# A change to a kernel

A Trainium2 kernel in raw Bass. Each change is traced through the code before it is run; then its result is given, and at the end why.

## The inputs

From the reference program:

~~~python
D_MODEL = 1024
BATCH = 1
SEQ = 512
DEPTH = 2
DEC_BATCH = 1
DEC_SEQ = 256
PAST_LEN = 128
HEAD_DIM = 64
N_ATT_HEADS = 8
N_KV_HEADS = 2
ATT_WIDTH = N_ATT_HEADS * HEAD_DIM
KV_WIDTH = N_KV_HEADS * HEAD_DIM
WINDOW = 128
BLOCK = 128
ROT_DIM = HEAD_DIM // 4
ROPE_THETA = 500000.0
MLSTM_WIDTH = D_MODEL - ATT_WIDTH
N_MLSTM_HEADS = 4
MLSTM_HEAD_DIM = MLSTM_WIDTH // N_MLSTM_HEADS
CHUNK = 128
CONV_WIDTH = 3
MIX_WIDTH = ATT_WIDTH + MLSTM_WIDTH
OFF_AQ = 0
OFF_AK = OFF_AQ + ATT_WIDTH
OFF_AV = OFF_AK + KV_WIDTH
OFF_MQ = OFF_AV + KV_WIDTH
OFF_MK = OFF_MQ + MLSTM_WIDTH
OFF_MV = OFF_MK + MLSTM_WIDTH
OFF_MO = OFF_MV + MLSTM_WIDTH
OFF_G = OFF_MO + MLSTM_WIDTH
N_GATE_COLS = 4 * N_MLSTM_HEADS
IN_WIDTH = OFF_G + N_GATE_COLS
N_MEM = 256
N_X_HEADS = 4
X_HEAD_DIM = D_MODEL // N_X_HEADS
N_EXPERTS = 16
N_GROUPS = 4
EXPERTS_PER_GROUP = N_EXPERTS // N_GROUPS
TOP_K = 2
D_FF_EXPERT = 512
MOE_BLOCK = 128
ALPHA = (2.0 * DEPTH) ** 0.25
BETA = (8.0 * DEPTH) ** -0.25
~~~

The reference program's inputs, by name, type and shape:

~~~text
x_prompt: float32 [1, 512, 1024]
x_sample: float32 [1, 256, 1024]
mem_prompt: float32 [1, 256, 1024]
mem_sample: float32 [1, 256, 1024]
w_in: float32 [2, 1024, 2832]
gate_bias: float32 [2, 16]
conv_w: float32 [2, 3, 1024]
conv_b: float32 [2, 1024]
attn_sink: float32 [2, 8]
attn_norm_g: float32 [2, 512]
mlstm_norm_g: float32 [2, 512]
w_out: float32 [2, 1024, 1024]
ln1_g: float32 [2, 1024]
ln1_b: float32 [2, 1024]
wq_mem: float32 [2, 1024, 1024]
wkv_mem: float32 [2, 1024, 2048]
wo_mem: float32 [2, 1024, 1024]
ln2_g: float32 [2, 1024]
ln2_b: float32 [2, 1024]
router_w: float32 [1024, 16]
router_bias: float32 [16]
w_gate: float32 [2, 16, 1024, 512]
w_up: float32 [2, 16, 1024, 512]
w_down: float32 [2, 16, 512, 1024]
ln3_g: float32 [2, 1024]
ln3_b: float32 [2, 1024]
~~~

## The kernel

This version passes the check below. Parts that the changes do not touch are left out, as marked.

~~~python
from contextlib import ExitStack
import numpy as np
import concourse.bass as bass
from concourse import mybir
F32 = mybir.dt.float32
F32R = mybir.dt.float32r
I32 = mybir.dt.int32
U32 = mybir.dt.uint32
ALU = mybir.AluOpType
ACT = mybir.ActivationFunctionType
AX = mybir.AxisListType
P = 128
DEPTH = 2
D = 1024
KD = D // P
SEQS = (512, 256)
T = sum(SEQS)
NC = T // P
# ... lines 19 to 25 left out
ATT = NH * HD
# ... lines 27 to 30 left out
HALF = ROT // 2
# ... lines 32 to 37 left out
XD = D // XH
NE = 16
GROUPS = 4
# ... lines 41 to 47 stand in the diff
FAR = 1.0e6
C_ID, C_STRICT, C_ONES, C_MASK = 0, 128, 256, 384
# ... lines 50 to 53 left out
C_FWD = C_SIN + NC * HALF
# ... lines 55 to 61 stand in the diff
SW_DIR = 1280
# ... lines 63 to 66 left out
Z_S, Z_PT = 0, GRP * 384
# ... lines 68 to 74 stand in the diff
    c[:, C_ONES:C_ONES + P] = 1.0
    c[:, C_MASK:C_MASK + P] = np.where(p[None, :] >= p[:, None], 0.0, NEG)
    c[:, C_MASK + 2 * P:C_MASK + 3 * P] = np.where(p[None, :] <= p[:, None], 0.0, NEG)
# ... lines 78 to 81 left out
    for ch in range(NC):
# ... lines 83 to 85 left out
        c[:, C_SIN + ch * HALF:C_SIN + (ch + 1) * HALF] = np.sin(ang)
    c[0:4, C_FWD] = 1.0
    c[4:8, C_BWD] = 1.0
# ... lines 89 to 94 stand in the diff
          + [("v", c) for c in range(NC)] + [("o", c) for c in range(NC)])
# ... lines 96 to 99 left out
OUT_ORDER = ([("yt", c, 1) for c in range(4)] + [("wo", 0, 0), ("wo", 0, 1)] + [("yt", c, 1) for c in (4, 5)]
             + [("wo", c, h) for c in (1, 2) for h in range(2)] + [("mt", k) for k in range(KD)]
# ... lines 102 to 110 stand in the diff
    s = SEQ_OF[c]
    lo, hi = max(c - 1, BASE[s]), min(c + 1, BASE[s] + CHUNKS[s] - 1)
    return lo, hi - lo + 1, (lo - c + 1) * P
def tile_plan():
    place, used, turn = {}, [0] * 8, {}
    def add(key, banks):
        b = banks[turn.get(banks, 0) % len(banks)]
        turn[banks] = turn.get(banks, 0) + 1
        place[key] = (b, used[b])
        used[b] += 1
# ... lines 121 to 158 left out
    for key in OUT_ORDER:
        add(key, every)
    for keys in QUARTERS:
        for key in keys:
# ... lines 163 to 171 left out
    for i in range(12):
# ... lines 173 to 175 left out
        if i % 4 == 3:
            for m in range(4):
                add(("ox", i // 4, m), (3, 4))
            if i // 4:
                for c in (2 * (i // 4) - 2, 2 * (i // 4) - 1):
# ... lines 181 to 188 stand in the diff
            add(("xn", c, h), every)
    return place, before_experts
# ... lines 191 to 198 left out
UNIT = {name: n for n, (name, _) in enumerate(UNITS)}
AHEAD = SLOTS
assert DEPTH == 2 and [name for name, _ in UNITS[:AHEAD]] == ["kvg", "q", "mk"]
def build_program(nc, x_prompt, x_sample, mem_prompt, mem_sample, w_in, gate_bias, conv_w, conv_b, attn_sink,
# ... lines 203 to 210 stand in the diff
        def sem(name):
            s = ctx.enter_context(nc.semaphore(name))
            return s
        layer_sems = []
        def lsem(name):
            s = sem(name)
            layer_sems.append(s)
            return s
# ... lines 219 to 226 left out
        xT = xt_t[:, :].rearrange("p (k t) -> p k t", k=KD)
# ... lines 228 to 233 left out
        rrow = sb("running_max_rows", T)
        cst = sb("constants", C_ALL)
# ... lines 236 to 240 left out
        rw_t = sb("router_weights", KD * NE)
        rbias = sb("router_bias_rows", NE)
        zn = sb("z_by_token", NC * 8)
# ... lines 244 to 249 stand in the diff
        one = cst[:, C_ONE:C_ONE + 1]
        def unit_view(name, cols, k=KD):
            s = UNIT[name] % SLOTS
            return ring[:, s * 4096:s * 4096 + k * cols].rearrange("p (k n) -> p k n", k=k)
# ... lines 254 to 284 left out
        xb = xt_t[:, 0:1024]
# ... lines 286 to 290 left out
        zero_rows = y[:, NC - 1, ATT:D]
        r_at = [0]
        def rt(n, dt=F32):
            a = y_t[:, r_at[0]:r_at[0] + n]
# ... lines 295 to 310 stand in the diff
        router_loaded = sem("router_loaded")
        ahead = [sem(f"unit_loaded_ahead{n}") for n in range(AHEAD)]
        start_turned = sem("x_turned")
        start_left = sem("x_left_taken")
        start_right = sem("x_right_taken")
        zeros_made = sem("zeros_made")
        zeros_stored = sem("zeros_stored")
# ... lines 318 to 347 left out
        x_ready = lsem("x_ready")
# ... lines 349 to 357 stand in the diff
        d_loaded = lsem("down_weights_loaded")
        xT_filled = lsem("block_xT_filled")
# ... lines 360 to 381 left out
        def tile_filled(eng, key):
            b, use = TILES[key]
            eng.wait_ge(filled[b], use + 1)
        def tile_drained(eng, key):
            b, use = TILES[key]
            eng.wait_ge(drained[b], use + 1)
        def bank_of(key):
            return banks[TILES[key][0]]
        def drain_sem(key):
            return drained[TILES[key][0]]
# ... lines 392 to 409 left out
        X_PARTS = ((0, 2), (2, 2), (4, 2))
# ... lines 411 to 417 stand in the diff
                load_ahead(sp, 0)
                sp.dma_start(rw_t[:, :].rearrange("p (k e) -> p k e", k=KD),
                             router_w.rearrange("(k p) e -> p k e", p=P)).then_inc(router_loaded, 16)
                sp.dma_start(rbias[:, :], router_bias.partition_broadcast(P)).then_inc(router_loaded, 16)
# ... lines 422 to 449 left out
        with nc.Fori(0, DEPTH) as l:
            with nc.Block() as block:
                @block.sync
                def _(sp):
# ... lines 454 to 469 left out
                    for n, (name, last) in enumerate(UNITS[AHEAD:], AHEAD):
                        load_unit(name, last, n)
# ... lines 472 to 497 stand in the diff
                    with sp.If(l < DEPTH - 1):
                        sp.wait_ge(ln_gained, 2)
                        sp.wait_ge(g_filled, n_blocks + 1)
                        sp.wait_ge(u_filled, n_blocks + 1)
                        sp.wait_ge(y_filled, 2 * n_blocks + 1)
# ... lines 503 to 509 left out
                def _(pool):
                    nc.gpsimd.memset(va[:, :, :, MD:MD + 1], 1.0).then_inc(ones_made, 1)
                    m = 0
                    for g, (h, s) in enumerate(ML_GROUPS):
                        for sc in range(CHUNKS[s]):
                            for d in range(2):
                                pool.wait_ge(d_exp, m + 1)
                                diag = dec[:, m // 2 % 2, d, 0:P] if d == 0 else dec[:, m // 2 % 2, d, sc * P:(sc + 1) * P]
                                sign = 1 if d == 0 else -1
# ... lines 519 to 533 stand in the diff
                    for c in range(NC):
# ... lines 535 to 541 stand in the diff
                        nc.gpsimd.tensor_tensor(x[:, c, :], x[:, c, :], lnb, ALU.add).then_inc(x_out, 1)
                @block.scalar
                def _(act):
                    steps = [0]
                    def step(ins):
                        steps[0] += 1
                        ins.then_inc(act_done, 1)
                        act.wait_ge(act_done, steps[0])
                    signals = {}
                    def own(sem_):
                        signals[sem_.name] = signals.get(sem_.name, 0) + 1
                        act.wait_ge(sem_, signals[sem_.name])
# ... lines 554 to 593 left out
                    def stream_tile(key):
# ... lines 595 to 603 left out
                        elif key[0] == "v":
                            tile_filled(act, key)
                            nc.scalar.activation(va[:, key[1], :, 0:MD], bank_of(key)[:, :].rearrange("p (h d) -> p h d", h=MH),
                                                 ACT.Copy).then_inc(drain_sem(key), 1)
                            tile_drained(act, key)
# ... lines 609 to 615 stand in the diff
# ... lines 616 to 657 left out
                            tile_drained(act, ("rb", g, 0))
                            tile_drained(act, ("rb", g, 1))
# ... lines 660 to 781 left out
                    nc.scalar.activation(xpt[:, 2 * hp:2 * hp + 2, :, P:2 * P],
                                         bank_of(key)[:, :].rearrange("p (h m t) -> p h m t", h=2, m=MC),
                                         ACT.Copy).then_inc(drain_sem(key), 1)
# ... lines 785 to 798 stand in the diff
                    load_ln(2, ln3_g, ln3_b)
                    act.wait_ge(ids_ready, 1)
                    n_blocks = act.value_load(r_nbi[0:1, 0:1], min_val=1, max_val=BLOCKS)
                    act.sem_inc(g_ready, 1)
                    act.sem_inc(yl_ready, 1)
                    act.sem_inc(y_stored, 16)
# ... lines 805 to 843 left out
                def _(dve):
                    steps = [0]
                    def step(ins):
                        steps[0] += 1
                        ins.then_inc(dve_done, 1)
                        dve.wait_ge(dve_done, steps[0])
                    signals = {}
                    def own(sem_):
                        signals[sem_.name] = signals.get(sem_.name, 0) + 1
                        dve.wait_ge(sem_, signals[sem_.name])
# ... lines 854 to 870 left out
                    def rope(view, heads):
                        n = NC * heads * HALF
                        shape = [P, NC, heads, HALF]
# ... lines 874 to 1009 left out
                    for g in range(10):
                        if g < 8:
                            h, s = ML_GROUPS[g]
                            n = CHUNKS[s]
                            for sc in range(n):
                                key = ("st", g, sc)
                                tile_filled(dve, key)
                                for d in range(2):
                                    dve.wait_ge(d_masked, m + 1)
                                    lo, hi = (sc, n) if d == 0 else (0, sc + 1)
                                    ins = v.tensor_tensor(sw_at(g, d, n, sc, lo, hi), bank_of(key)[:, lo * P:hi * P],
# ... lines 1021 to 1046 left out
                        if g >= 2:
# ... lines 1048 to 1051 left out
                            for t in range(CHUNKS[s]):
                                o_ = y[:, BASE[s] + t, ATT + h * MD:ATT + (h + 1) * MD]
                                ins = v.scalar_tensor_tensor(out=o_, in0=hsc[:, gg % 2, t, :], scalar=st[:, b + t:b + t + 1],
# ... lines 1055 to 1057 left out
                    def ln_stats(i, c):
                        o = 40 + 2 * (i % 2)
                        b = st[:, 70:82]
                        v.bn_stats(b[:, 0:6], x[:, c, 0:512])
                        step(v.bn_stats(b[:, 6:12], x[:, c, 512:D]))
                        v.bn_aggr(st[:, o:o + 2], b).then_inc(ln_var, 1)
                        own(ln_var)
                    def ln_apply(i, c):
                        o = 40 + 2 * (i % 2)
                        dve.wait_ge(ln_rows_loaded[i // NC], 32)
                        dve.wait_ge(ln_rstd, i + 1)
                        step(v.scalar_tensor_tensor(out=x[:, c, :], in0=x[:, c, :], scalar=st[:, o:o + 1], in1=lng,
                                                    op0=ALU.subtract, op1=ALU.mult))
# ... lines 1071 to 1084 stand in the diff
                        ln_apply(i, c)
                    def low_quarter(q):
                        dve.wait_ge(w_hi, q + 1)
                        hi, low = quarter_parts(q)
                        v.tensor_tensor(low, quarter_raw(q), hi.bitcast(F32), ALU.subtract).then_inc(w_lo, 1)
# ... lines 1090 to 1123 left out
                    for i in range(12):
# ... lines 1125 to 1127 left out
                        if i % 4 == 3:
                            cp = i // 4
                            for mm in (1, 3):
                                key = ("ox", cp, mm)
                                tile_filled(dve, key)
                                v.tensor_copy(xT[:, 2 * mm:2 * mm + 2, cp * 256:(cp + 1) * 256],
                                              bank_of(key)[:, :].rearrange("p (k t) -> p k t", k=2)).then_inc(drain_sem(key), 1)
                                tile_drained(dve, key)
# ... lines 1136 to 1152 stand in the diff
                        vi = val.rearrange("p (g i) -> p g i", i=4).unsqueeze(3).broadcast_to(four)
                        vj = val.rearrange("p (g j) -> p g j", j=4).unsqueeze(2).broadcast_to(four)
                        tri = cst[:, C_TRI:C_TRI + 16].rearrange("p (i j) -> p i j", i=4).unsqueeze(1).broadcast_to(four)
                        v.tensor_tensor(b1, vj, vi, ALU.is_gt)
                        step(v.tensor_tensor(b2, vj, vi, ALU.is_equal))
# ... lines 1158 to 1217 stand in the diff
                    n_blocks = dve.value_load(r_nbi[0:1, 0:1], min_val=1, max_val=BLOCKS)
                    dve.sem_inc(h_done, 1)
                    dve.sem_inc(yr_ready, 1)
# ... lines 1221 to 1243 left out
                def _(pe):
                    def take(key):
                        b, use = TILES[key]
                        if use:
                            pe.wait_ge(drained[b], use)
                        return banks[b]
                    def done(ins, key):
                        ins.then_inc(filled[TILES[key][0]], 1)
# ... lines 1252 to 1262 left out
                    def product(key, n, lhs, rhs, ks=KD):
                        ps = take(key)
                        for k in range(ks):
                            ins = pe.matmul(ps[:, 0:n], lhs(k), rhs(k), start=(k == 0), stop=(k == ks - 1))
                        done(ins, key)
# ... lines 1268 to 1403 left out
                    s_ = UNIT["mem"] % SLOTS
# ... lines 1405 to 1460 left out
                    def cross_scores(i):
# ... lines 1462 to 1465 left out
                        for h in range(2):
                            for k in range(2):
                                j = 2 * (2 * hp + h) + k
# ... lines 1469 to 1481 stand in the diff
                        if i + 2 < 12:
# ... lines 1483 to 1485 left out
                        if i % 4 == 3:
# ... lines 1487 to 1499 left out
                            if cp:
# ... lines 1501 to 1503 left out
                                cross_out(2 * cp - 1)
                    for m in range(4):
# ... lines 1506 to 1540 stand in the diff
                    pe.sem_inc(u_filled, 1)
                    pe.sem_inc(y_filled, 1)
# ... lines 1543 to 1604 left out
def kernel(**inputs):
# ... lines 1606 to 1608 left out
    arrays, args = {}, []
    for name in _INS:
        a = np.ascontiguousarray(inputs[name])
# ... lines 1612 to 1618 stand in the diff
    return tuple(r.results[0][f"out_{i}"] for i in range(2))
~~~

## The check

Each version is built for the chip and then run in the instruction-level simulator with its race detector on. The run must end, and the outputs must be finite and agree with the reference within bounds. A version can fail by a data race, a semaphore race, a deadlock, NaN or inf, wrong values, a read of memory that it has not written, or a refusal by the build. The simulator fills memory that was never written with NaN and refuses most reads of bytes that still belong to an earlier tile. The race detector takes semaphore waits and drains, with what follows from them, as order. Queue order serves between TensorE's matmuls and transposes, except in the row-tile case below; on another engine it does not order a compute instruction's write after an earlier compute instruction's read, whatever the distance. It also counts as data races, when nothing orders them, two engines on one PSUM bank and 32-partition quadrant, reads included; two matmuls from different row tiles of one tiling mode into one bank and quadrant; and two Pool instructions in which different Q7 cores both read or both write the same 16 partitions, the cores being counted from each operand's start partition. A wait on an engine's compute instruction covers its earlier compute instructions. Most reads of SBUF or PSUM bytes last written under another tensor's name are refused, padding included.

## Change 1, to the kernel above

~~~diff
--- before.py
+++ after.py
@@ -41,7 +41,10 @@
 EPG = NE // GROUPS
 FF = 512
 BLOCKS = (2 * T - NE) // P + NE
-XBLOCKS = BLOCKS + 1
+XBLOCKS = BLOCKS + 2
+EXPERT_ROWS = T
+EXPERT_BLOCKS = EXPERT_ROWS // P
+ID_COLS = 16
 ALPHA = (2.0 * DEPTH) ** 0.25
 NEG = -1e30
 SLOTS = 3
@@ -55,7 +58,9 @@
 C_BWD, C_EPS_LN, C_EPS_RMS, C_ONE = C_FWD + 1, C_FWD + 2, C_FWD + 3, C_FWD + 4
 C_STEP = C_FWD + 5
 C_IOTA = C_STEP + NC
-C_ALL = C_IOTA + XBLOCKS
+C_BASE = C_IOTA + XBLOCKS
+C_ALL = C_BASE + NE
+C_ROWS = C_ALL + NC * ID_COLS
 M_QT, M_KT, M_KV, M_CONV = 0, 3072, 3840, 5376
 M_V = M_CONV + 8 * T
 M_ALL = M_V + NC * MH * (MD + 1)
@@ -68,7 +73,7 @@
 Z_R, Z_H = 0, 1024
 Z_ALL = 3080
 def constants():
-    c = np.zeros((P, C_ALL), np.float32)
+    c = np.zeros((P, C_ROWS), np.float32)
     p = np.arange(P)
     c[:, C_ID:C_ID + P] = np.eye(P)
     c[:, C_STRICT:C_STRICT + P] = p[:, None] < p[None, :]
@@ -89,6 +94,9 @@
     c[:, C_EPS_LN], c[:, C_EPS_RMS], c[:, C_ONE] = 1e-5, 1e-6, 1.0
     c[:, C_STEP:C_STEP + NC] = P * np.arange(NC)
     c[:, C_IOTA:C_IOTA + XBLOCKS] = np.arange(XBLOCKS)
+    c[:, C_BASE:C_BASE + NE] = EXPERT_ROWS * np.arange(NE)
+    tokens = (p[:, None] + P * np.arange(NC)[None, :]).astype(np.int32)
+    c[:, C_ALL:] = np.repeat(tokens, ID_COLS, axis=1).view(np.float32)
     return c
 GROUP_ORDER = [(c, n) for c in range(NC) for n in range(NKV)]
 STREAM = ([("cv", 4 + j, s) for j in range(4) for s in range(2)] + [("cv", j, s) for j in range(4) for s in range(2)]
@@ -102,9 +110,9 @@
              + [("wo", c, h) for c in range(3, NC) for h in range(2)])
 QUARTERS = [[("km", 2 * q), ("km", 2 * q + 1)] for q in range(4)] + [[("vm", q, 0), ("vm", q, 1)] for q in range(4)]
 ROUTER_PARTS = ((0, 4), (4, 1), (5, 1))
-ROUTER_ORDER = ([("wx", 4, 0), ("wx", 4, 1)] + [("x3", c, h) for c in (0, 1) for h in range(2)] + [("wx", 5, 0), ("wx", 5, 1)]
-                + [("x3", c, h) for c in (2, 3) for h in range(2)] + [("rl", 0)]
-                + [("x3", 4, 0), ("x3", 4, 1), ("rl", 1), ("x3", 5, 0), ("x3", 5, 1), ("rl", 2), ("rt",)])
+ROUTER_ORDER = ([("wx", 4, 0), ("wx", 4, 1)] + [("x3", c, h) for c in range(4) for h in range(2)] + [("rl", 0), ("wx", 5, 0),
+                ("x3", 4, 0), ("x3", 4, 1), ("rl", 1), ("rk", 0), ("wx", 5, 1), ("rk", 1), ("x3", 5, 0), ("x3", 5, 1),
+                ("rl", 2), ("rk", 2)])
 def slot_tiles(i):
     return STREAM[STARTS[i]:STARTS[i + 1]] if 0 <= i < 12 else []
 def keys_of(c):
@@ -181,8 +189,7 @@
                     for h in range(2):
                         add(("wx", c, h), (5, 6, 7))
     for key in ROUTER_ORDER:
-        add(key, {"wx": (5, 6, 7), "x3": (0, 1, 2, 3), "rl": (4, 5, 6), "rt": (7,)}[key[0]])
-    add(("rank",), (5,))
+        add(key, {"wx": (5, 6, 7), "x3": (0, 1, 2), "rl": (4,), "rk": (3,)}[key[0]])
     before_experts = list(used)
     for c in range(NC):
         for h in range(2):
@@ -203,8 +210,9 @@
                   attn_norm_g, mlstm_norm_g, w_out, ln1_g, ln1_b, wq_mem, wkv_mem, wo_mem, ln2_g, ln2_b,
                   router_w, router_bias, w_gate, w_up, w_down, ln3_g, ln3_b, consts, y_prompt, y_sample,
                   stop_after=None):
-    slots_x = nc.dram_tensor("slots_x", [XBLOCKS * P, D], F32).ap()
-    slots_y = nc.dram_tensor("slots_y", [XBLOCKS * P, D], F32).ap()
+    x_rows = nc.dram_tensor("x_rows", [T, D], F32).ap()
+    slot_tokens = nc.dram_tensor("slot_tokens", [NE * EXPERT_ROWS, ID_COLS], F32).ap()
+    slots_y = nc.dram_tensor("slots_y", [BLOCKS * P, D], F32).ap()
     with ExitStack() as ctx:
         def sb(name, cols, dt=F32):
             return ctx.enter_context(nc.sbuf_tensor(name, [P, cols], dt))
@@ -244,6 +252,7 @@
         thr = sb("floor_by_token", NC * 8)
         cwb = sb("conv_taps", 32)
         st = sb("small", 120)
+        block_tokens = sb("block_tokens", ID_COLS)
         ident = cst[:, C_ID:C_ID + P]
         eps_ln = cst[:, C_EPS_LN:C_EPS_LN + 1]
         eps_rms = cst[:, C_EPS_RMS:C_EPS_RMS + 1]
@@ -295,16 +304,20 @@
             r_at[0] += n
             return a if dt == F32 else a.bitcast(dt)
         NS_ = NC * NE
-        r_s, r_sel, r_gs, r_m, r_w, r_t1, r_t2 = rt(NS_), rt(NS_), rt(24), rt(NS_), rt(NS_), rt(NS_), rt(NS_)
-        r_beat, r_beat2 = rt(384), rt(384)
+        r_s, r_sel, r_gs, r_m, r_w, r_t1 = rt(NS_), rt(NS_), rt(24), rt(NS_), rt(NS_), rt(NS_)
+        r_beat, r_beat2 = rt(256), rt(256)
         r_rank, r_gr, r_sum = rt(NS_), rt(24), rt(NC)
-        r_tot, r_cnt, r_nb, r_end, r_start, r_slot = rt(NS_), rt(NE), rt(NE), rt(NE), rt(NE), rt(NS_)
-        r_cmp, r_be, r_bei = rt(XBLOCKS * NE), rt(XBLOCKS), rt(XBLOCKS, I32)
+        r_before = rt(2 * NE)
+        r_nb, r_end, r_start, r_slot = rt(NE), rt(NE), rt(NE), rt(NS_)
+        r_cmp, r_cmp2 = rt(XBLOCKS * NE), rt(XBLOCKS * NE)
+        r_be, r_bei, r_first, r_row = rt(XBLOCKS), rt(XBLOCKS, I32), rt(XBLOCKS), rt(XBLOCKS, I32)
         r_nbi = rt(1, I32)
         r_slots, gw = rt(2 * NC), rt(2 * NC)
         slot_ids = rt(2 * NC, I32)
+        y_ids = rt(2 * NC, I32)
+        r_move = rt(NE)
+        tokens = rrow[:, 0:NC * ID_COLS].rearrange("p (c n) -> p c n", c=NC)
         gath = mix[:, 0:2 * NC * D].rearrange("p (a c d) -> p a c d", a=2, c=NC)
-        scattered = sem("slots_scattered")
         gathered = [sem(f"outputs_gathered{c}") for c in range(NC)]
         consts_loaded = sem("constants_loaded")
         x_in = [sem(f"x_loaded{i}") for i in range(3)]
@@ -349,9 +362,17 @@
         xm_ready = lsem("cross_max_ready")
         xe_ready = lsem("cross_exp_ready")
         xp_ready = lsem("cross_probs_ready")
+        sig_ready = lsem("router_exp_ready")
         mask_ready = lsem("expert_mask_ready")
+        ids_loaded = lsem("block_tokens_loaded")
+        tokens_loaded = lsem("token_numbers_loaded")
         slots_ready = lsem("slots_ready")
         ids_ready = lsem("block_experts_ready")
+        y_ids_ready = lsem("output_slots_ready")
+        scattered = lsem("slots_scattered")
+        x_saved = lsem("x_rows_saved")
+        gather_turn = lsem("block_gather_turn")
+        load_turn = lsem("block_tokens_turn")
         x_loaded = lsem("block_x_loaded")
         g_loaded = lsem("gate_weights_loaded")
         u_loaded = lsem("up_weights_loaded")
@@ -411,7 +432,7 @@
         with nc.Block() as start:
             @start.sync
             def _(sp):
-                sp.dma_start(cst[:, :], consts).then_inc(consts_loaded, 16)
+                sp.dma_start(cst[:, :], consts[:, 0:C_ALL]).then_inc(consts_loaded, 16)
                 xp_src = x_prompt[0].rearrange("(c p) d -> p c d", p=P)
                 for i, src in enumerate((xp_src[:, 0:2, :], xp_src[:, 2:4, :], x_sample[0].rearrange("(c p) d -> p c d", p=P))):
                     sp.dma_start(x[:, 2 * i:2 * i + 2, :], src).then_inc(x_in[i], 16)
@@ -472,26 +493,38 @@
                         if n == AHEAD + 1:
                             sp.wait_ge(zeros_made, 1)
                             with sp.If(l < 1):
-                                for slots in (slots_x, slots_y):
-                                    for h in range(2):
-                                        sp.dma_start(slots.rearrange("(b p) (h d) -> p b h d", p=P, h=2)[:, :, h, :],
-                                                     zero_rows.unsqueeze(1).broadcast_to([P, XBLOCKS, 512])).then_inc(zeros_stored, 16)
+                                each = NE * EXPERT_ROWS * ID_COLS // (P * 512)
+                                sp.dma_start(slot_tokens.rearrange("(p r) n -> p (r n)", p=P).rearrange("p (b n) -> p b n", b=each),
+                                             zero_rows.unsqueeze(1).broadcast_to([P, each, 512])).then_inc(zeros_stored, 16)
+                                for h in range(2):
+                                    sp.dma_start(slots_y.rearrange("(b p) d -> p b d", p=P)[:, :, 512 * h:512 * h + 512],
+                                                 zero_rows.unsqueeze(1).broadcast_to([P, BLOCKS, 512])).then_inc(zeros_stored, 16)
+                    tile_filled(sp, ("rb", 7, 1))
+                    sp.dma_start(rrow[:, 0:NC * ID_COLS], consts[:, C_ALL:C_ROWS]).then_inc(tokens_loaded, 16)
+                    for c in range(NC):
+                        sp.wait_ge(x_ready, NC + c + 1)
+                        sp.dma_start(x_rows[c * P:(c + 1) * P, :], x[:, c, :]).then_inc(x_saved, 16)
                     sp.wait_ge(ids_ready, 1)
                     n_blocks = sp.value_load(r_nbi[0:1, 0:1], min_val=1, max_val=BLOCKS)
                     tile_filled(sp, UNITS[-1][1])
-                    sp.wait_ge(scattered, l * (16 * 2 * NC) + 16 * 2 * NC)
-                    sp.dma_start(xb, slots_x[0:P, :]).then_inc(x_loaded, 16)
+                    sp.wait_ge(scattered, 16 * 2 * NC)
+                    by_block = slot_tokens.rearrange("(b p) n -> b p n", p=P)
+                    def load_tokens(at):
+                        row = sp.value_load(r_row[0:1, at], min_val=0, max_val=NE * EXPERT_BLOCKS - 1)
+                        sp.dma_start(block_tokens[:, :], by_block[row, :, :]).then_inc(ids_loaded, 16)
+                    load_tokens(slice(0, 1))
                     gs, us, ds = 2, 0, 1
                     with sp.Fori(0, n_blocks) as b:
                         e = sp.value_load(r_bei[0:1, bass.ds(b, 1)], min_val=0, max_val=NE - 1)
+                        sp.wait_ge(x_loaded, 16 * b + 16)
+                        sp.sem_inc(load_turn, 1)
+                        load_tokens(bass.ds(b + 1, 1))
                         wv = ring[:, gs * 4096:(gs + 1) * 4096].rearrange("p (k n) -> p k n", k=KD)
                         sp.wait_ge(g_filled, b + 1)
                         sp.dma_start(wv, w_gate[l, e].rearrange("(k p) n -> p k n", p=P)).then_inc(g_loaded, 16)
                         wv = ring[:, us * 4096:(us + 1) * 4096].rearrange("p (k n) -> p k n", k=KD)
                         sp.wait_ge(u_filled, b + 1)
                         sp.dma_start(wv, w_up[l, e].rearrange("(k p) n -> p k n", p=P)).then_inc(u_loaded, 16)
-                        sp.wait_ge(xT_filled, 2 * b + 2)
-                        sp.dma_start(xb, slots_x.rearrange("(b p) d -> b p d", p=P)[b + 1]).then_inc(x_loaded, 16)
                         wv = ring[:, ds * 4096:(ds + 1) * 4096].rearrange("p (k n) -> p k n", k=4)
                         sp.wait_ge(y_filled, 2 * b + 1)
                         sp.dma_start(wv, w_down[l, e].rearrange("(k p) n -> p k n", p=P)).then_inc(d_loaded, 16)
@@ -519,15 +552,30 @@
                                 nc.gpsimd.affine_select(out=diag, in_=diag, compare_op=ALU.is_ge, fill=0.0, base=0,
                                                         pattern=[[sign, P]], channel_multiplier=-sign).then_inc(d_masked, 1)
                                 m += 1
-                    pool.wait_ge(slots_ready, 1)
-                    pool.wait_ge(zeros_stored, 64)
-                    for a in range(2):
-                        for c in range(NC):
-                            nc.gpsimd.indirect_dma_start(
-                                slots_x[:, :], bass.IndirectOffsetOnAxis(ap=slot_ids[:, a * NC + c:a * NC + c + 1].bitcast(U32), axis=0),
-                                x[:, c, :], None).then_inc(scattered, 16)
+                    pool.wait_ge(zeros_stored, 48)
+                    pool.wait_ge(tokens_loaded, 16)
+                    for g, (c0, n) in enumerate(ROUTER_PARTS):
+                        pool.wait_ge(slots_ready, g + 1)
+                        for c in range(c0, c0 + n):
+                            for a in range(2):
+                                nc.gpsimd.indirect_dma_start(
+                                    slot_tokens[:, :], bass.IndirectOffsetOnAxis(ap=slot_ids[:, a * NC + c:a * NC + c + 1].bitcast(U32), axis=0),
+                                    tokens[:, c, :], None).then_inc(scattered, 16)
                     pool.wait_ge(ids_ready, 1)
                     n_blocks = pool.value_load(r_nbi[0:1, 0:1], min_val=1, max_val=BLOCKS)
+                    def gather_block():
+                        nc.gpsimd.indirect_dma_start(
+                            xb, None, x_rows[:, :],
+                            bass.IndirectOffsetOnAxis(ap=block_tokens[:, 0:1].bitcast(U32), axis=0)).then_inc(x_loaded, 16)
+                    pool.wait_ge(x_saved, 16 * NC)
+                    pool.wait_ge(ids_loaded, 16)
+                    gather_block()
+                    with pool.Fori(0, n_blocks) as b:
+                        pool.wait_ge(xT_filled, 2 * b + 2)
+                        pool.wait_ge(ids_loaded, 16 * b + 32)
+                        pool.sem_inc(gather_turn, 1)
+                        gather_block()
+                    pool.wait_ge(y_ids_ready, 1)
                     pool.wait_ge(y_stored, 16 * n_blocks + 16)
                     pool.sem_inc(all_stored, 1)
                     pool.wait_ge(all_stored, 1)
@@ -535,7 +583,7 @@
                         for a in range(2):
                             nc.gpsimd.indirect_dma_start(
                                 gath[:, a, c, :], None, slots_y[:, :],
-                                bass.IndirectOffsetOnAxis(ap=slot_ids[:, a * NC + c:a * NC + c + 1].bitcast(U32), axis=0)).then_inc(gathered[c], 16)
+                                bass.IndirectOffsetOnAxis(ap=y_ids[:, a * NC + c:a * NC + c + 1].bitcast(U32), axis=0)).then_inc(gathered[c], 16)
                     pool.wait_ge(ln_rows_loaded[2], 32)
                     for c in range(NC):
                         pool.wait_ge(ln_scaled, c + 1)
@@ -609,7 +657,7 @@
                         else:
                             tile_filled(act, key)
                             if key[1] == NC - 1:
-                                act.wait_ge(zeros_stored, 64)
+                                act.wait_ge(zeros_stored, 48)
                             nc.scalar.activation(y[:, key[1], ATT:D], bank_of(key)[:, :], ACT.Exp, scale=-1.0).then_inc(drain_sem(key), 1)
                             tile_drained(act, key)
                     def square_of(c):
@@ -785,14 +833,14 @@
                     tile_drained(act, key)
                     cross_tail(2)
                     for key in ROUTER_ORDER:
-                        if key[0] == "wx" and key[2] == 0:
+                        if key[0] == "wx" and key[2] == 1:
                             ln_scale(xl + key[1])
                         elif key[0] == "x3":
                             drain_turned(key, key[1], key[2])
                         elif key[0] == "rl":
                             c0, n = ROUTER_PARTS[key[1]]
                             tile_filled(act, key)
-                            nc.scalar.activation(rrow[0:NE, c0 * P:(c0 + n) * P], bank_of(key)[0:NE, 0:n * P], ACT.Exp,
+                            nc.scalar.activation(r_s[:, c0 * NE:(c0 + n) * NE], bank_of(key)[:, 0:n * NE], ACT.Exp,
                                                  scale=-1.0).then_inc(drain_sem(key), 1)
                             tile_drained(act, key)
                     act.wait_ge(x_ready, 2 * NC)
@@ -1071,14 +1119,16 @@
                         v.scalar_tensor_tensor(out=x[:, c, :], in0=x[:, c, :], scalar=st[:, o + 1:o + 2], in1=lnb,
                                                op0=ALU.mult, op1=ALU.add).then_inc(x_ready, 1)
                         own(x_ready)
+                    def residual_half(c, name, h):
+                        key = (name, c, h)
+                        tile_filled(dve, key)
+                        xh = x[:, c, 512 * h:512 * h + 512]
+                        v.scalar_tensor_tensor(out=xh, in0=xh, scalar=ALPHA, in1=bank_of(key)[:, :],
+                                               op0=ALU.mult, op1=ALU.add).then_inc(drain_sem(key), 1)
+                        tile_drained(dve, key)
                     def residual_ln(i, c, name):
                         for h in range(2):
-                            key = (name, c, h)
-                            tile_filled(dve, key)
-                            xh = x[:, c, 512 * h:512 * h + 512]
-                            v.scalar_tensor_tensor(out=xh, in0=xh, scalar=ALPHA, in1=bank_of(key)[:, :],
-                                                   op0=ALU.mult, op1=ALU.add).then_inc(drain_sem(key), 1)
-                            tile_drained(dve, key)
+                            residual_half(c, name, h)
                         tile_drained(dve, (name, c, 0))
                         tile_drained(dve, (name, c, 1))
                         ln_stats(i, c)
@@ -1136,17 +1186,12 @@
                             if cp:
                                 for c in (2 * cp - 2, 2 * cp - 1):
                                     residual_ln(NC + c, c, "wx")
-                    for c in (4, 5):
-                        residual_ln(NC + c, c, "wx")
-                    tile_filled(dve, ("rt",))
-                    v.tensor_scalar(r_s, bank_of(("rt",))[:, 0:NS_], 1.0, None, ALU.add).then_inc(drain_sem(("rt",)), 1)
-                    tile_drained(dve, ("rt",))
-                    step(v.reciprocal(r_s, r_s))
-                    def by_chunk(a):
-                        return a.rearrange("p (c e) -> p c e", c=NC)
-                    def to_chunks(a):
-                        return a.unsqueeze(1).broadcast_to([P, NC, NE])
-                    step(v.tensor_tensor(by_chunk(r_sel), by_chunk(r_s), to_chunks(rbias[:, :]), ALU.add))
+                    def part(a, c0, n, w=NE):
+                        return a[:, c0 * w:(c0 + n) * w]
+                    def by_chunk(a, n):
+                        return a.rearrange("p (c e) -> p c e", c=n)
+                    def to_chunks(a, n):
+                        return a.unsqueeze(1).broadcast_to([P, n, NE])
                     def ranks(val, n, out):
                         b1, b2 = (a[:, 0:n * 16].rearrange("p (g i j) -> p g i j", i=4, j=4) for a in (r_beat, r_beat2))
                         four = [P, n, 4, 4]
@@ -1158,60 +1203,105 @@
                         step(v.tensor_tensor(b2, b2, tri, ALU.mult))
                         step(v.tensor_tensor(b1, b1, b2, ALU.add))
                         step(v.tensor_reduce(out, b1, AX.X, ALU.add))
-                    ranks(r_sel, 24, r_rank)
-                    step(v.tensor_scalar(r_m, r_rank, 1.5, None, ALU.is_lt))
-                    step(v.tensor_tensor(r_t1, r_m, r_sel, ALU.mult))
-                    step(v.tensor_reduce(r_gs, r_t1.rearrange("p (g i) -> p g i", i=4), AX.X, ALU.add))
-                    ranks(r_gs, NC, r_gr)
-                    step(v.tensor_scalar(r_gr, r_gr, 0.5, None, ALU.is_lt))
-                    m_ = r_m.rearrange("p (g i) -> p g i", i=4)
-                    v.tensor_tensor(m_, m_, r_gr.unsqueeze(2).broadcast_to([P, 24, 4]), ALU.mult).then_inc(mask_ready, 1)
-                    own(mask_ready)
-                    dve.wait_ge(mask_ready, 1)
-                    key = ("rank",)
-                    tile_filled(dve, key)
-                    v.tensor_copy(r_slot, bank_of(key)[:, 0:NS_])
-                    v.tensor_copy(r_tot, bank_of(key)[:, NS_:2 * NS_]).then_inc(drain_sem(key), 1)
-                    tile_drained(dve, key)
-                    step(v.memset(r_cnt, 0.0))
-                    tile_drained(dve, key)
-                    for c in range(NC):
-                        sl = slice(c * NE, (c + 1) * NE)
-                        step(v.tensor_tensor(r_slot[:, sl], r_slot[:, sl], r_cnt, ALU.add))
-                        step(v.tensor_tensor(r_cnt, r_cnt, r_tot[:, sl], ALU.add))
+                    def choose(g):
+                        c0, n = ROUTER_PARTS[g]
+                        s_, sel, m_, rank = (part(a, c0, n) for a in (r_s, r_sel, r_m, r_rank))
+                        gs_, gr_ = part(r_gs, c0, n, GROUPS), part(r_gr, c0, n, GROUPS)
+                        t1 = r_t1[:, 0:n * NE]
+                        tile_drained(dve, ("rl", g))
+                        step(v.tensor_scalar(s_, s_, 1.0, None, ALU.add))
+                        step(v.reciprocal(s_, s_))
+                        step(v.tensor_tensor(by_chunk(sel, n), by_chunk(s_, n), to_chunks(rbias[:, :], n), ALU.add))
+                        ranks(sel, n * GROUPS, rank)
+                        step(v.scalar_tensor_tensor(out=t1, in0=rank, scalar=1.5, in1=sel, op0=ALU.is_lt, op1=ALU.mult))
+                        step(v.tensor_reduce(gs_, t1.rearrange("p (g i) -> p g i", i=4), AX.X, ALU.add))
+                        ranks(gs_, n, gr_)
+                        step(v.tensor_scalar(gr_, gr_, 0.5, None, ALU.is_lt))
+                        if g:
+                            before = r_before[:, 0:NE]
+                            if g == 1:
+                                v.tensor_reduce(before, part(r_m, 0, 4).rearrange("p (c e) -> p e c", c=4), AX.X, ALU.add)
+                            else:
+                                v.tensor_tensor(r_before[:, NE:2 * NE], before, part(r_m, 4, 1), ALU.add)
+                        v.scalar_tensor_tensor(out=m_.rearrange("p (g i) -> p g i", i=4), in0=rank.rearrange("p (g i) -> p g i", i=4),
+                                               scalar=1.5, in1=gr_.unsqueeze(2).broadcast_to([P, n * GROUPS, EPG]),
+                                               op0=ALU.is_lt, op1=ALU.mult).then_inc(mask_ready, 1)
+                        own(mask_ready)
+                    def place(g):
+                        c0, n = ROUTER_PARTS[g]
+                        key = ("rk", g)
+                        slot, m_, t1 = part(r_slot, c0, n), part(r_m, c0, n), r_t1[:, 0:n * NE]
+                        sa, sb_ = r_slots[:, c0:c0 + n], r_slots[:, NC + c0:NC + c0 + n]
+                        tile_filled(dve, key)
+                        if g == 2:
+                            v.tensor_copy(r_end, bank_of(key)[:, NE:2 * NE])
+                        v.tensor_tensor(by_chunk(slot, n), by_chunk(bank_of(key)[:, 0:n * NE], n),
+                                        to_chunks(cst[:, C_BASE:C_BASE + NE], n), ALU.add).then_inc(drain_sem(key), 1)
+                        tile_drained(dve, key)
+                        step(v.tensor_tensor(t1, slot, m_, ALU.mult))
+                        step(v.tensor_reduce(sb_, by_chunk(t1, n), AX.X, ALU.max))
+                        v.tensor_copy(slot_ids[:, NC + c0:NC + c0 + n], sb_)
+                        step(v.scalar_tensor_tensor(out=t1, in0=slot, scalar=FAR, in1=m_, op0=ALU.subtract, op1=ALU.mult))
+                        step(v.tensor_reduce(sa, by_chunk(t1, n), AX.X, ALU.min))
+                        step(v.tensor_scalar(sa, sa, FAR, None, ALU.add))
+                        v.tensor_copy(slot_ids[:, c0:c0 + n], sa).then_inc(slots_ready, 1)
+                        own(slots_ready)
+                    residual_ln(NC + 4, 4, "wx")
+                    choose(0)
+                    residual_half(5, "wx", 0)
+                    choose(1)
+                    place(0)
+                    residual_half(5, "wx", 1)
+                    tile_drained(dve, ("wx", 5, 0))
+                    tile_drained(dve, ("wx", 5, 1))
+                    ln_stats(NC + 5, 5)
+                    ln_apply(NC + 5, 5)
+                    place(1)
+                    choose(2)
+                    place(2)
                     cmp_ = r_cmp[:, 0:NE * NC].rearrange("p (e j) -> p e j", e=NE)
-                    step(v.tensor_tensor(cmp_, r_cnt.unsqueeze(2).broadcast_to([P, NE, NC]),
+                    step(v.tensor_tensor(cmp_, r_end.unsqueeze(2).broadcast_to([P, NE, NC]),
                                          cst[:, C_STEP:C_STEP + NC].unsqueeze(1).broadcast_to([P, NE, NC]), ALU.is_gt))
                     step(v.tensor_reduce(r_nb, cmp_, AX.X, ALU.add))
                     step(v.tensor_tensor_scan(r_end, cst[:, C_ONES:C_ONES + NE], r_nb, 0.0, ALU.mult, ALU.add))
                     step(v.tensor_tensor(r_start, r_end, r_nb, ALU.subtract))
-                    step(v.tensor_scalar(r_start, r_start, float(P), None, ALU.mult))
-                    step(v.tensor_tensor(by_chunk(r_slot), by_chunk(r_slot), to_chunks(r_start), ALU.add))
-                    sa, sb_ = r_slots[:, 0:NC], r_slots[:, NC:2 * NC]
-                    step(v.tensor_tensor(r_t1, r_slot, r_m, ALU.mult))
-                    step(v.tensor_reduce(sb_, by_chunk(r_t1), AX.X, ALU.max))
-                    step(v.tensor_scalar(r_t1, r_slot, FAR, None, ALU.subtract))
-                    step(v.tensor_tensor(r_t1, r_t1, r_m, ALU.mult))
-                    step(v.tensor_scalar(r_t1, r_t1, FAR, None, ALU.add))
-                    step(v.tensor_reduce(sa, by_chunk(r_t1), AX.X, ALU.min))
-                    v.tensor_copy(slot_ids, r_slots).then_inc(slots_ready, 1)
-                    cmp_ = r_cmp[:, :].rearrange("p (b e) -> p b e", e=NE)
+                    cmp_, cmp2 = (a[:, :].rearrange("p (b e) -> p b e", e=NE) for a in (r_cmp, r_cmp2))
                     shape = [P, XBLOCKS, NE]
-                    step(v.tensor_tensor(cmp_, cst[:, C_IOTA:C_IOTA + XBLOCKS].unsqueeze(2).broadcast_to(shape),
-                                         r_end.unsqueeze(1).broadcast_to(shape), ALU.is_ge))
-                    step(v.tensor_reduce(r_be, cmp_, AX.X, ALU.add))
-                    v.tensor_scalar(r_bei, r_be, float(NE - 1), None, ALU.min)
+                    block = cst[:, C_IOTA:C_IOTA + XBLOCKS]
+                    v.tensor_tensor(cmp_, block.unsqueeze(2).broadcast_to(shape), r_end.unsqueeze(1).broadcast_to(shape), ALU.is_ge)
+                    step(v.tensor_tensor(cmp2, block.unsqueeze(2).broadcast_to(shape),
+                                         r_start.unsqueeze(1).broadcast_to(shape), ALU.is_ge))
+                    v.tensor_reduce(r_be, cmp_, AX.X, ALU.add)
+                    step(v.tensor_tensor(cmp2, cmp2, r_start.unsqueeze(1).broadcast_to(shape), ALU.mult))
+                    v.tensor_scalar(r_be, r_be, float(NE - 1), None, ALU.min)
+                    step(v.tensor_reduce(r_first, cmp2, AX.X, ALU.max))
+                    step(v.tensor_tensor(r_first, block, r_first, ALU.subtract))
+                    step(v.tensor_scalar(r_first, r_first, float(EXPERT_BLOCKS - 1), None, ALU.min))
+                    v.tensor_copy(r_bei, r_be)
+                    v.scalar_tensor_tensor(out=r_row, in0=r_be, scalar=float(EXPERT_BLOCKS), in1=r_first, op0=ALU.mult, op1=ALU.add)
                     v.tensor_copy(r_nbi, r_end[:, NE - 1:NE]).then_inc(ids_ready, 1)
                     own(ids_ready)
+                    sa, sb_ = r_slots[:, 0:NC], r_slots[:, NC:2 * NC]
+                    step(v.scalar_tensor_tensor(out=r_move, in0=r_start, scalar=float(P), in1=cst[:, C_BASE:C_BASE + NE],
+                                                op0=ALU.mult, op1=ALU.subtract))
+                    step(v.tensor_tensor(by_chunk(r_slot, NC), by_chunk(r_slot, NC), to_chunks(r_move, NC), ALU.add))
+                    step(v.tensor_tensor(r_t1, r_slot, r_m, ALU.mult))
+                    step(v.tensor_reduce(sb_, by_chunk(r_t1, NC), AX.X, ALU.max))
+                    v.tensor_copy(y_ids[:, NC:2 * NC], sb_)
+                    step(v.scalar_tensor_tensor(out=r_t1, in0=r_slot, scalar=FAR, in1=r_m, op0=ALU.subtract, op1=ALU.mult))
+                    step(v.tensor_reduce(sa, by_chunk(r_t1, NC), AX.X, ALU.min))
+                    step(v.tensor_scalar(sa, sa, FAR, None, ALU.add))
+                    v.tensor_copy(y_ids[:, 0:NC], sa).then_inc(y_ids_ready, 1)
+                    own(y_ids_ready)
                     step(v.tensor_tensor(r_w, r_s, r_m, ALU.mult))
-                    step(v.tensor_reduce(r_sum, by_chunk(r_w), AX.X, ALU.add))
+                    step(v.tensor_reduce(r_sum, by_chunk(r_w, NC), AX.X, ALU.add))
                     step(v.reciprocal(r_sum, r_sum))
-                    step(v.tensor_tensor(by_chunk(r_w), by_chunk(r_w), r_sum.unsqueeze(2).broadcast_to([P, NC, NE]), ALU.mult))
+                    step(v.tensor_tensor(by_chunk(r_w, NC), by_chunk(r_w, NC), r_sum.unsqueeze(2).broadcast_to([P, NC, NE]), ALU.mult))
                     for a, s_ in ((0, sa), (1, sb_)):
-                        step(v.tensor_tensor(by_chunk(r_t1), by_chunk(r_slot), s_.unsqueeze(2).broadcast_to([P, NC, NE]), ALU.is_equal))
+                        step(v.tensor_tensor(by_chunk(r_t1, NC), by_chunk(r_slot, NC), s_.unsqueeze(2).broadcast_to([P, NC, NE]), ALU.is_equal))
                         step(v.tensor_tensor(r_t1, r_t1, r_w, ALU.mult))
-                        step(v.tensor_reduce(gw[:, a * NC:(a + 1) * NC], by_chunk(r_t1), AX.X, ALU.add))
-                    dve.wait_ge(scattered, l * (16 * 2 * NC) + 16 * 2 * NC)
+                        step(v.tensor_reduce(gw[:, a * NC:(a + 1) * NC], by_chunk(r_t1, NC), AX.X, ALU.add))
+                    dve.wait_ge(x_saved, 16 * NC)
                     for c in range(NC):
                         step(v.tensor_scalar(x[:, c, :], x[:, c, :], ALPHA, None, ALU.mult))
                     dve.wait_ge(ids_ready, 1)
@@ -1469,13 +1559,15 @@
                                 ins = pe.matmul(ps[:, h * NMEM:(h + 1) * NMEM], qx[:, j, c * P:(c + 1) * P],
                                                 km[:, j, mo:mo + NMEM], start=(k == 0), stop=(k == 1))
                         done(ins, key)
+                    w2 = [unit_view("wx0", 512), unit_view("wx1", 512)]
+                    def cross_half(c, h):
+                        product(("wx", c, h), 512, lambda k: xT[:, k, c * P:(c + 1) * P], lambda k: w2[h][:, k, :])
                     def cross_out(c):
                         if c == 0:
                             unit_ready("wx0")
                             unit_ready("wx1")
-                        w2 = [unit_view("wx0", 512), unit_view("wx1", 512)]
                         for h in range(2):
-                            product(("wx", c, h), 512, lambda k: xT[:, k, c * P:(c + 1) * P], lambda k: w2[h][:, k, :])
+                            cross_half(c, h)
                     cross_scores(0)
                     cross_scores(1)
                     for i in range(12):
@@ -1506,35 +1598,46 @@
                         tile_drained(pe, ("ox", 2, m))
                     pe.wait_ge(router_loaded, 32)
                     rw = rw_t[:, :].rearrange("p (k e) -> p k e", k=KD)
+                    strict, ones = cst[:, C_STRICT:C_STRICT + P], cst[:, C_ONES:C_ONES + P]
+                    def mask(c):
+                        return r_m[:, c * NE:(c + 1) * NE]
                     for key in ROUTER_ORDER:
                         if key[0] == "wx":
-                            if key[2] == 0:
-                                cross_out(key[1])
+                            cross_half(key[1], key[2])
                         elif key[0] == "x3":
                             _, c, h = key
                             pe.wait_ge(x_ready, NC + c + 1)
                             turn4(key, lambda k: x[:, c, (4 * h + k) * P:(4 * h + k + 1) * P])
                         elif key[0] == "rl":
                             c0, n = ROUTER_PARTS[key[1]]
+                            ps = take(key)
                             for c in range(c0, c0 + n):
                                 for h in range(2):
                                     tile_drained(pe, ("x3", c, h))
-                            ps = take(key)
-                            for k in range(KD):
-                                ins = pe.matmul(ps[0:NE, 0:n * P], rw[:, k, :], xT[:, k, c0 * P:(c0 + n) * P],
-                                                start=(k == 0), stop=(k == KD - 1))
+                                for k in range(KD):
+                                    ins = pe.matmul(ps[:, (c - c0) * NE:(c - c0 + 1) * NE], xT[:, k, c * P:(c + 1) * P], rw[:, k, :],
+                                                    start=(k == 0), stop=(k == KD - 1))
                             done(ins, key)
                         else:
-                            for i in range(3):
-                                tile_drained(pe, ("rl", i))
+                            g = key[1]
+                            c0, n = ROUTER_PARTS[g]
+                            pe.wait_ge(mask_ready, g + 1)
                             ps = take(key)
-                            for c in range(NC):
-                                ins = pe.transpose(ps[:, c * NE:(c + 1) * NE], rrow[0:NE, c * P:(c + 1) * P], ident[0:NE, 0:NE])
+                            for c in range(c0, c0 + n):
+                                out = ps[:, (c - c0) * NE:(c - c0 + 1) * NE]
+                                if g == 0:
+                                    ins = pe.matmul(out, strict, mask(c), start=True, stop=(c == 0))
+                                    for q in range(c):
+                                        ins = pe.matmul(out, ones, mask(q), start=False, stop=(q == c - 1))
+                                else:
+                                    before = r_before[:, (g - 1) * NE:g * NE]
+                                    pe.matmul(out, strict, mask(c), start=True, stop=False)
+                                    ins = pe.matmul(out, ones, before, start=False, stop=True)
+                            if g == 2:
+                                out = ps[:, NE:2 * NE]
+                                pe.matmul(out, ones, before, start=True, stop=False)
+                                ins = pe.matmul(out, ones, mask(NC - 1), start=False, stop=True)
                             done(ins, key)
-                    pe.wait_ge(mask_ready, 1)
-                    ps = take(("rank",))
-                    pe.matmul(ps[:, 0:NS_], cst[:, C_STRICT:C_STRICT + P], r_m, start=True, stop=True)
-                    done(pe.matmul(ps[:, NS_:2 * NS_], cst[:, C_ONES:C_ONES + P], r_m, start=True, stop=True), ("rank",))
                     pe.wait_ge(ids_ready, 1)
                     n_blocks = pe.value_load(r_nbi[0:1, 0:1], min_val=1, max_val=BLOCKS)
                     pe.sem_inc(g_filled, 1)
@@ -1612,7 +1715,7 @@
         arrays[f"in_{name}"] = a
         args.append(nc.dram_tensor(f"in_{name}", a.shape, mybir.dt.from_np(a.dtype), kind="ExternalInput").ap())
     arrays["in_consts"] = constants()
-    args.append(nc.dram_tensor("in_consts", [P, C_ALL], F32, kind="ExternalInput").ap())
+    args.append(nc.dram_tensor("in_consts", [P, C_ROWS], F32, kind="ExternalInput").ap())
     outs = [nc.dram_tensor(f"out_{i}", [1, n, D], F32, kind="ExternalOutput").ap() for i, n in enumerate(SEQS)]
     build_program(nc, *args, *outs)
     r = _run(nc, [arrays], core_ids=[0])
~~~

### Trace

1. Hunks in order.
 - Constants: BLOCKS = 1520//128 + 16 = 27, XBLOCKS = 29, EXPERT_ROWS = 768, EXPERT_BLOCKS = 6. The constants gain `C_BASE` and 96 token-number columns that stay in DRAM.
 - Tile plan: `ROUTER_ORDER` is re-ordered, with wx on (5,6,7), x3 on (0,1,2), rl on 4 and rk on 3.
 - Memory: `x_rows`, `slot_tokens` [12288,16], a smaller `slots_y`, SBUF `block_tokens`, and a new `rt` layout in `y_t`.
 - Semaphores: eight layer semaphores, with `scattered` now among them.
 - SP: zero stores, token load, x stores, `load_tokens`.
 - Pool: scatters per part, gather loop, `y_ids`.
 - ACT: wait of 48, `ln_scale` at h = 1, exp straight into `r_s`.
 - DVE: choose/place per part, block tables, `y_ids`.
 - PE: rl with tokens as output partitions, rk accumulation.

2. Sizes. `rt` adds 504 + 512 + 126 + 32 + 144 + 928 + 116 + 1 + 48 + 16 = 2427 columns, inside the chunks of `y` that precede `zero_rows` (from column 5632). `ranks` on 4 chunks uses 16·16 = 256 columns of each beat buffer, which now have 256. The SBUF growth is about 33 columns (17 in `cst`, 16 in `block_tokens`), 132 bytes; the total cannot be formed.

3. Zero stores. each = 12288·16/65536 = 3, and the view is [P,3,512] on both sides. The increments are one DMA plus two halves, so 48. Both `wait_ge(zeros_stored, 48)` match. In layer 1 the rows hold old token numbers, still 0..767, so no index is unwritten or out of range.

4. Token load: `tile_filled(sp, ("rb", 7, 1))` and then a DMA into `rrow[:, 0:96]`. Does anything read the running-max rows later? PE reads before that tile are covered, since MATMULs complete in program order per the Trainium skill's TensorE page. The remaining readers of `rrow` are in omitted lines, so nothing more can be charged here. The old ACT write and PE transposes of `rrow` are both removed. Pool waits `tokens_loaded` 16 before reading.

5. Can the new router order deadlock?
 - PE: wx 4, x3 0..3, rl 0, wx(5,0), x3 4, rl 1, rk 0, wx(5,1), rk 1, x3 5, rl 2, rk 2.
 - DVE: LN of 4, choose(0), half (5,0), choose(1), place(0), half (5,1), LN of 5, place(1), choose(2), place(2).
 - x3 4 needs `x_ready` 11, given before choose(0). rk 0 needs mask 1; choose(0) needs only rl 0, which ACT drains after x3 3. choose(1) needs rl 1, which precedes rk 0 on PE. rk 1 needs rk 0 drained by place(0), and place(0) needs nothing later than rk 0.
 - x3 5 needs `x_ready` 12. That needs ACT's `ln_scale` at wx(5,1), which on ACT follows rl 1 and precedes x3 5.
 No cycle remains.

6. Does x3 overwrite xT that wx 5 still reads? x3 c is drained into chunk c only. wx(5,1) reads columns 640:768, and x3 5 follows it on PE, so its drain is later too. x3 4 follows wx 4 likewise.

7. PSUM. rk 0 for c = 3: strict·mask(3) with start, then ones·mask(0..2). Groups in bank 3 run one after another. The Trainium skill's PSUM page says a first matmul clears bits, not data, so finished columns survive. g = 2 writes columns 0:16 and 16:32 in turn; DVE reads both after `tile_filled`, and the drain increment sits on the second read. rl does the same in bank 4. `take` holds each refill until the drain, so there is no bank collision.

8. `r_before`: choose(1) writes columns 0:16 from chunks 0–3, and choose(2) writes 16:32 by adding chunk 4. Each write precedes the instruction that increments `mask_ready`, whose wait covers it. PE uses (g-1)·16 and for the total adds mask(5). The counts are right, and the two writes use disjoint columns.

9. Placement. slot = rank + 768·e < 12288. `(slot - 1e6)·m` is exact in fp32, so min plus FAR gives the lower slot and max the upper. `slot_ids` columns of one part are written before `slots_ready` g+1; Pool reads only those columns. t1 is rewritten only after a stepped reduce. The last part's wait, `own(slots_ready)`, also covers the `tensor_copy` of sb_ into `slot_ids`.

10. Block tables. r_be counts ends ≤ b, and r_first = b minus the largest start ≤ b, capped at 5. Row = 6·be + first. For b = n_blocks this stays ≤ 15·6+5 = 95, inside the `value_load` bound. The unstepped `tensor_reduce(r_be)` is covered by the next step before the in-place min. `r_bei` and `r_row` precede the instruction that increments `ids_ready`.

11. Expert loop, n blocks. SP loads tokens 0 (ids 16); Pool gathers block 0 (x_loaded 16).
 - SP trip 0: waits 16, loads tokens 1 (ids 32). Pool trip 0: waits xT_filled 2 and ids 32, gathers 1.
 - Trip b: SP waits 16b+16 before overwriting `block_tokens`, so the index column has been consumed. Pool waits 2b+2 before overwriting `xb`.
 - Last trip: gather n brings x_loaded to 16n+16, the count the old SP loop also reached. Its final waiter is in omitted lines. Only one gather and one token load are in flight at a time, so no wait is ambiguous. ids_loaded's last value 16n+16 is waited for by Pool.

12. First gather into `xb`: Pool has `ids_ready`, which follows rk 2, hence every PE read of xT, and `x_saved` 96 for all of `x_rows`. SP read `slot_tokens` only after `scattered` 192 = 12·16.

13. Removed waits. DVE's wait on `scattered` guarded x against the old scatter's reads. The reader is now the SP store, and `dve.wait_ge(x_saved, 16 * NC)` precedes the ALPHA multiply; PE's x reads are covered by rk 2. SP's x stores wait `NC + c + 1`, the second layer norm's signal.

14. Does ACT write `r_s` too early, while y is still read? rl 0 follows all the output-projection and wx products of chunks 0–4 on PE, and the transposes of y are far earlier. DVE picks it up after `tile_drained(dve, ("rl", g))`. `rbias` is ordered through PE's `router_loaded` 32, rl and ACT.

15. `y_ids`: the move is 128·start − 768·e, giving 128·start + rank < 3456 rows of `slots_y`. sa and sb_ are recomputed before the equality test against the moved slots, and r_w masks unselected experts. Pool waits `y_ids_ready`. An int32 output from `scalar_tensor_tensor` into `r_row` resembles the old float-to-int32 `tensor_scalar` write to `r_bei`; the Trainium skill does not say more.

16. Weighing. No fault follows from the printed lines. The riskiest access is the indirect gather into `xb` with its reused `block_tokens`, closed by `sp.wait_ge(x_loaded, 16 * b + 16)` and `pool.wait_ge(xT_filled, 2 * b + 2)`. What is left is the early DMA into `rrow`, whose other readers are not printed. The forecast is a pass.

Verdict before the run: it passes the check (chance of passing: 77 in 100).

### Result

The version failed with a semaphore race.

~~~text
SemaphoreRace: Pool (I-6838) drains, which waits for semaphore $178 slots_scattered to reach 384, the software DGE's count for the DMAs it queued on it, but the semaphore is at 192 after being decremented or cleared without a dma_reset: on hardware Pool is still waiting (dma_reset the semaphore before clearing it).
~~~

## Trying a fix

In layer 1 a Pool drain expects `slots_scattered` at 384, the software DGE's running count: 12 scatters of 16 in each of two layers. The semaphore holds 192, only layer 1's share. The change moved it from `sem` to `scattered = lsem("slots_scattered")`, and such semaphores are likely cleared between layers, while the DGE's count runs on. It needs a semaphore that is never cleared and SP's wait at l·192 + 192. The same slip stands in `gather_block`: `x_loaded` is an `lsem`, and its DMA moved from SP to Pool. Its total depends on each layer's `n_blocks`, and its PE waits are likely in left-out lines. So each layer's gathers get their own uncleared semaphore, and Pool raises `x_loaded` by 16 itself after each landing.

~~~diff
--- before.py
+++ after.py
@@ -370,5 +370,6 @@
         ids_ready = lsem("block_experts_ready")
         y_ids_ready = lsem("output_slots_ready")
-        scattered = lsem("slots_scattered")
+        scattered = sem("slots_scattered")
+        x_gathered = [sem(f"block_x_gathered{i}") for i in range(DEPTH)]
         x_saved = lsem("x_rows_saved")
         gather_turn = lsem("block_gather_turn")
@@ -508,5 +509,5 @@
                     n_blocks = sp.value_load(r_nbi[0:1, 0:1], min_val=1, max_val=BLOCKS)
                     tile_filled(sp, UNITS[-1][1])
-                    sp.wait_ge(scattered, 16 * 2 * NC)
+                    sp.wait_ge(scattered, l * (16 * 2 * NC) + 16 * 2 * NC)
                     by_block = slot_tokens.rearrange("(b p) n -> b p n", p=P)
                     def load_tokens(at):
@@ -564,16 +565,23 @@
                     pool.wait_ge(ids_ready, 1)
                     n_blocks = pool.value_load(r_nbi[0:1, 0:1], min_val=1, max_val=BLOCKS)
-                    def gather_block():
+                    def gather_block(landed, count):
                         nc.gpsimd.indirect_dma_start(
                             xb, None, x_rows[:, :],
-                            bass.IndirectOffsetOnAxis(ap=block_tokens[:, 0:1].bitcast(U32), axis=0)).then_inc(x_loaded, 16)
+                            bass.IndirectOffsetOnAxis(ap=block_tokens[:, 0:1].bitcast(U32), axis=0)).then_inc(landed, 16)
+                        pool.wait_ge(landed, count)
+                        pool.sem_inc(x_loaded, 16)
+                    def gather_blocks(landed):
+                        gather_block(landed, 16)
+                        with pool.Fori(0, n_blocks) as b:
+                            pool.wait_ge(xT_filled, 2 * b + 2)
+                            pool.wait_ge(ids_loaded, 16 * b + 32)
+                            pool.sem_inc(gather_turn, 1)
+                            gather_block(landed, 16 * b + 32)
                     pool.wait_ge(x_saved, 16 * NC)
                     pool.wait_ge(ids_loaded, 16)
-                    gather_block()
-                    with pool.Fori(0, n_blocks) as b:
-                        pool.wait_ge(xT_filled, 2 * b + 2)
-                        pool.wait_ge(ids_loaded, 16 * b + 32)
-                        pool.sem_inc(gather_turn, 1)
-                        gather_block()
+                    with pool.If(l < 1):
+                        gather_blocks(x_gathered[0])
+                    with pool.If(l > 0):
+                        gather_blocks(x_gathered[1])
                     pool.wait_ge(y_ids_ready, 1)
                     pool.wait_ge(y_stored, 16 * n_blocks + 16)
~~~

No semaphore raised by a printed Pool DMA is then cleared. `scattered` reaches 192 and 384, matching SP's waits, and each gather semaphore serves one layer and counts from 0. `x_loaded` keeps its counts of 16·b + 16, raised only after the data landed, so PE and SP order as before; Pool waits only for its own DMA and adds no cycle. Risks are two more semaphores, the loop inside `pool.If`, the `l > 0` comparison, and faults in layer 1 that the stop hid. Chance of passing: 70 in 100.

The patched version passed the check.

The run confirms that the patched version passes in the simulator; it was not run on a chip. Each semaphore that a printed Pool DMA raises now keeps its value past the layer, so it stays equal to the software DGE's count; the patch cures the fault and keeps the change whole. The `x_loaded` half was never tested alone, and no message named it. The message says that `scattered` was decremented or cleared; that this befalls every layer semaphore, `x_loaded` included, and where PE waits for `x_loaded`, are inferences about left-out lines. Given up: Pool now holds its queue until each gather, the last included, has landed.

## Why change 1 failed

The deciding rule is that the software DGE keeps a running count for each semaphore its DMAs raise, and a clear without a reset leaves that count behind. It comes from the message alone, which says that on hardware Pool would still wait; no chip run shows it. Before the change `scattered` was a plain `sem` whose waits carried an `l *` term, and `x_loaded` was raised by SP's DMAs.

The trace in hindsight. Step 1 noted "with `scattered` now among them" and no later step followed it. Step 12 checked SP's wait within one layer only: "`scattered` 192 = 12·16". The printed code showed the contrast: `gathered` stays a plain `sem`, while `scattered` moves to `lsem` and its waits lose their `l *` term. Carrying the sum of step 12 on to l = 1 gives 384 queued by Pool, against the 192 that a semaphore cleared between layers would hold.

Step 11 has the same gap. It traced `x_loaded` within one layer, to 16n+16, "the count the old SP loop also reached", without asking what the change of issuer from SP to Pool does to a layer semaphore. The patched version leaves those counts as they are and moves only the DMA's own signal elsewhere.

Step 16 therefore forecast a pass wrongly and named the wrong riskiest point: the gather's ordering, not the life of `scattered` and `x_loaded` across layers. Its list of what was left, the DMA into `rrow` alone, missed the left-out code that clears semaphores. The sums 2427 columns, 33 new columns, 48 and row bound 95 recount correctly.

To carry over. When a change makes Pool-issued DMAs raise a semaphore that is cleared each layer, compare the total queued over all layers with the value left after the clear, and look for a `dma_reset` before it. Check this both where the semaphore changes kind and where the DMA changes issuing engine.
